# A change to a kernel

A Trainium2 kernel in raw Bass. Each change is traced through the code before it is run; then its result is given, and at the end why.

## The inputs

From the reference program:

~~~python
D_MODEL = 1024
BATCH = 1
SEQ = 256
DEPTH = 2
DEC_BATCH = 8
DEC_SEQ = 1
PAST_LEN = 2048
PAGE_SIZE = 128
RWKV_HEADS = 8
RWKV_HEAD_DIM = 64
RWKV_WIDTH = RWKV_HEADS * RWKV_HEAD_DIM
DECAY_LORA = 64
ICLR_LORA = 64
GATE_LORA = 128
GN_EPS = 64e-5
MLA_HEADS = 8
QK_NOPE_DIM = 64
QK_ROPE_DIM = 32
V_HEAD_DIM = 64
MLA_WIDTH = MLA_HEADS * V_HEAD_DIM
Q_LORA = 256
KV_LORA = 128
ROPE_THETA = 10000.0
MLA_SCALE = (QK_NOPE_DIM + QK_ROPE_DIM) ** -0.5
Q_BLOCK = 128
RWKV_PROJ = 3 * RWKV_WIDTH + DECAY_LORA + ICLR_LORA + GATE_LORA
MLA_PROJ = Q_LORA + KV_LORA + QK_ROPE_DIM
IN_PROJ = RWKV_PROJ + MLA_PROJ
MIX_WIDTH = RWKV_WIDTH + MLA_WIDTH
N_MEM = 256
MEM_HEADS = 4
MEM_HEAD_DIM = D_MODEL // MEM_HEADS
D_FF = 2816
RMS_EPS = 1e-6
kernel_name = 'hymba_rwkv7_mla_macaron_step'
~~~

The reference program's inputs, by name, type and shape:

~~~text
x_prompt: float32 [1, 256, 1024]
x_sample: float32 [8, 1, 1024]
cache_ckv: float32 [2, 160, 128, 128]
cache_krope: float32 [2, 160, 128, 32]
state_wkv: float32 [2, 8, 8, 64, 64]
state_shift: float32 [2, 8, 1792]
cache_mem_k: float32 [2, 8, 256, 4, 256]
cache_mem_v: float32 [2, 8, 256, 4, 256]
page_table: int32 [8, 16]
mem_prompt: float32 [1, 256, 1024]
norm_ffn1: float32 [2, 1024]
ffn1_w_gate: float32 [2, 1024, 2816]
ffn1_w_up: float32 [2, 1024, 2816]
ffn1_w_down: float32 [2, 2816, 1024]
norm_mix: float32 [2, 1024]
w_in: float32 [2, 1024, 2208]
shift_mu: float32 [2, 1792]
rwkv_w0: float32 [2, 512]
rwkv_w_up: float32 [2, 64, 512]
rwkv_a0: float32 [2, 512]
rwkv_a_up: float32 [2, 64, 512]
rwkv_g_up: float32 [2, 128, 512]
rwkv_k_k: float32 [2, 512]
rwkv_k_a: float32 [2, 512]
rwkv_r_k: float32 [2, 8, 64]
rwkv_gn_w: float32 [2, 512]
rwkv_gn_b: float32 [2, 512]
mla_q_norm: float32 [2, 256]
mla_w_uq: float32 [2, 256, 768]
mla_kv_norm: float32 [2, 128]
mla_w_uk: float32 [2, 128, 8, 64]
mla_w_uv: float32 [2, 128, 8, 64]
w_out: float32 [2, 1024, 1024]
norm_cross: float32 [2, 1024]
norm_mem: float32 [2, 1024]
mem_w_q: float32 [2, 1024, 1024]
mem_w_k: float32 [2, 1024, 1024]
mem_w_v: float32 [2, 1024, 1024]
mem_w_o: float32 [2, 1024, 1024]
norm_ffn2: float32 [2, 1024]
ffn2_w_gate: float32 [2, 1024, 2816]
ffn2_w_up: float32 [2, 1024, 2816]
ffn2_w_down: float32 [2, 2816, 1024]
norm_final: float32 [1024]
~~~

## The kernel

This version passes the check below. Parts that the changes do not touch are left out, as marked.

~~~python
from contextlib import ExitStack
import numpy as np
import concourse.bass as bass
from concourse import mybir
ALU = mybir.AluOpType
ACT = mybir.ActivationFunctionType
AX = mybir.AxisListType
F32 = mybir.dt.float32
I32 = mybir.dt.int32
P = 128
DEPTH, D, SEQ, NS = 2, 1024, 256, 8
NT = SEQ + NS
KD = D // P
FF = 2816
KF = FF // P
HT = NT // 2
KH = KD // 2
PAIRS = KD // 2
PARTS = (4, 4, 3)
NU, NC3 = KF, 3 * PAIRS
# ... lines 21 to 29 left out
CHUNK = 64
LEVELS = 6
MH, MD, NM = 4, 256, 256
MLA_SCALE = (NOPE + ROPE) ** -0.5
MEM_SCALE = MD ** -0.5
# ... lines 35 to 37 left out
VEC = {}
# ... lines 39 to 42 left out
NV = sum(t for _, t in VEC.values())
# ... lines 44 to 48 left out
NC_ = sum(t for _, t in CON.values())
# ... lines 50 to 66 left out
UNITS = [(0, 0, 4), (0, 4, 4)] + [(1, h, 2) for h in range(0, H, 2)]
class Signal:
    def __init__(self, name, sem, total, where, unit):
        self.name, self.sem, self.unit, self.where = name, sem, unit, where
        self.base, self.per = total
        self.count = {"before": 0, "layer": 0, "after": 0}
    def by(self, instruction, times=1):
        instruction.then_inc(self.sem, self.unit)
        self.count[self.where["phase"]] += times
    def grant(self, engine):
        engine.sem_inc(self.sem, self.unit)
        self.count["before"] += 1
    def at(self, k):
        phase = self.where["phase"]
        if phase == "before":
            return self.sem, self.unit * k
        if phase == "after":
            return self.sem, self.unit * (self.base + DEPTH * self.per + k)
        return self.sem, self.where["layer"] * (self.unit * self.per) + (k + self.base) * self.unit
class Milestone:
    def __init__(self, shared, places):
        self.shared, self.known, self.places = shared, places, []
    def by(self, instruction):
        self.shared.by(instruction)
        self.places.append(self.shared.count["layer"])
    def at(self, k):
        places = self.places if len(self.places) >= k else self.known
        return self.shared.at(places[k - 1] if places else 1)
# ... lines 95 to 105 left out
class Chain:
    def __init__(self, engine, done):
        self.engine, self.done = engine, done
    def __call__(self, instruction, signal=None):
        signal = signal or self.done
        signal.by(instruction)
        events = len(signal.places) if isinstance(signal, Milestone) else signal.count[signal.where["phase"]]
        self.engine.wait_ge(*signal.at(events))
class Region:
    def __init__(self, tensor, start, end):
        self.tensor, self.at, self.end = tensor, start, end
# ... lines 117 to 126 left out
def build(nc, t, totals):
    ctx = ExitStack()
    where = {"phase": "before", "layer": 0}
    signals, milestones = {}, {}
    def signal(name):
        if name in MILESTONE_OF:
            if name not in milestones:
                milestones[name] = Milestone(signal(MILESTONE_OF[name]), totals.get(name, []))
            return milestones[name]
        if name not in signals:
            unit = 16 if "loaded" in name or "spread" in name or "stored" in name else 1
            signals[name] = Signal(name, ctx.enter_context(nc.semaphore(name)), totals.get(name, (0, 0)), where, unit)
        return signals[name]
    def sbuf(name, shape, dtype=F32):
        return ctx.enter_context(nc.sbuf_tensor(name, shape, dtype))
    with ctx:
        ctx.enter_context(nc.allow_non_contiguous_dma("small strided pieces"))
        bank = [ctx.enter_context(nc.psum_tensor(f"bank{i}", [P, 512], F32)) for i in range(8)]
        con = sbuf("con", [P, NC_])
        vectors = sbuf("vectors", [P, DEPTH * NV + KD])
        vec = sbuf("vec", [P, NV])
        ones = sbuf("ones", [P, P])
        xT = sbuf("xT", [P, KD, NT])
        hT = sbuf("hT", [P, KD, NT])
        sq = sbuf("sq", [P, KD, NT])
        rstd = sbuf("rstd", [P, NT])
        next_gain = sbuf("next_gain", [P, KD])
        ring_a = sbuf("ring_a", [P, 2, 2, KD, P])
# ... lines 155 to 158 left out
        spare = sbuf("spare", [P, 1])
        page_table = sbuf("page_table", [1, NS * JS], I32)
        ARENA = 25140
        arena = sbuf("arena", [P, ARENA])
# ... lines 163 to 168 left out
        def v(name, k=0):
            at, _ = VEC[name]
# ... lines 171 to 176 left out
        squares, mem_squares, mem_r = sq[:, 2, :], sq[:, 3, :], sq[:, 4, 0:NM]
        r = Region(arena, 0, ARENA)
        hidden = r.take(KF, NT)
        silu = r.take(2, NT)
        hidden_t = r.take(KF // 2, 4, HT)
        sums = [r.take(3, KH * P) for _ in range(2)]
# ... lines 183 to 209 left out
        h_t = r.take(4, KH, HT)
# ... lines 211 to 257 left out
        kk = r.take(NJ, NT)
# ... lines 259 to 261 left out
        S = r.take(32, HD)
# ... lines 263 to 273 left out
        gate, bonus = w1, small[:, 0:NJ * NT].rearrange("p (j t) -> p j t", j=NJ)
# ... lines 275 to 285 left out
        def load_page(engine, loaded, layer, b, j, at, times=1):
# ... lines 287 to 303 left out
        unit_slots = far_units + [ring_a[:, u].rearrange("p g k n -> p (g k n)") for u in range(2)]
        down_all = ring_b[:].rearrange("p u k n -> p (u k n)")
        down_at = [4 * P * sum(PARTS[:c]) for c in range(4)]
        down_slots = [down_all[:, down_at[c]:down_at[c + 1]] for c in range(3)]
        product = [(bank[3 * u], bank[3 * u + 1], bank[3 * u + 2]) for u in range(2)]
        scratch = sq[:, 3:KD, :].rearrange("p k n -> p (k n)")
        left = [scratch[:, 660 * u:660 * u + 2 * HT] for u in range(2)]
        right = [scratch[:, 660 * u + 2 * HT:660 * u + 660] for u in range(2)]
        first_product, crossed = scratch[:, 660:660 + HT], scratch[:, 660 + HT:660 + 3 * HT]
        def quarter(slot, i, j):
            n = slot.shape[1] // 4
            return slot[:, n * (2 * i + j):n * (2 * i + j) + n]
        def tile_of(part, k):
            return part[:, P * k:P * k + P]
        def halves(ap):
            return ap[:, 0:HT], ap[:, HT:NT]
# ... lines 320 to 328 left out
        def mm(out, lhsT, rhs, start=True, stop=True):
            return nc.tensor.matmul(out, lhsT, rhs, start=start, stop=stop)
# ... lines 331 to 333 left out
        def wait_apart(engine, *waits):
            for s, value in waits:
                engine.wait_ge(s, value)
            if engine.engine in kept:
                engine.reg_alu(kept[engine.engine], kept[engine.engine], 16 * 3, ALU.bitwise_and)
# ... lines 339 to 344 stand in the diff
        @block.sync
        def _(sp):
            where["phase"] = "before"
            loaded = signal("inputs_loaded")
# ... lines 349 to 357 stand in the diff
                with sp.Fori(0, NU // 4) as i:
                    for n in range(4):
                        sp.wait_ge(*signal("unit_used").at(NU * f - 1 + 4 * i + n))
                        signal(f"unit_loaded{n}").by(sp.dma_start(
                            unit_slots[n], gu[layer, 4 * i + n + 2].rearrange("p g k n -> p (g k n)")), NU // 4)
                sp.wait_ge(loaded.sem, 16 * 3)
                for m in range(PAIRS):
                    for n in range(3):
                        sp.wait_ge(*signal("part_used").at(NC3 * f + max(0, 3 * (m - 1) + n + 1)))
# ... lines 367 to 378 left out
            def blocks(layer):
                for n in range(C_BLOCKS):
                    if n == C_OUT:
                        for b in range(2, NS):
                            sp.wait_ge(*(signal("pv_ready").at(b - 3) if b > 3 else signal("proj_ready").at(18)))
                            sp.sem_inc(signal("record_free").sem, 1)
                            _, numbers = nc.values_load_multi_w_load_instructions(
# ... lines 386 to 389 left out
                        sp.wait_ge(*signal("pv_ready").at(7))
                        sp.sem_inc(signal("record_free").sem, 1)
                    if n != C_EARLY:
                        m, slot, _ = place(n)
                        sp.wait_ge(*(used(m - C_SLOTS) if m >= C_SLOTS else signal("cross_ready").at(0)))
                        signal(f"block_loaded{slot}").by(
                            sp.dma_start(ring_c[:, slot], t["blocks"][layer, n]))
                    if n == C_OUT + 1:
                        sp.wait_ge(*signal("operands_ready").at(2))
                        for b in range(2):
                            signal(f"mem_k_loaded{b}").by(
                                sp.dma_start(mem_slot(b), t["mem_k"][layer, b].rearrange("p a b -> p (a b)")))
            where["phase"] = "layer"
            with sp.Fori(0, DEPTH) as layer:
                where["layer"] = layer
# ... lines 405 to 410 stand in the diff
                sp.wait_ge(*signal(name).at(done))
                signal("y_stored").by(sp.dma_start(t["y"][:, a:b, :], hT[:, a:b, :]))
            sp.wait_ge(*signal("y_stored").at(3))
        @block.gpsimd
        def _(pool):
# ... lines 416 to 421 stand in the diff
                where["layer"] = layer
                wait_apart(pool, signal("mix_added").at(0),
                           signal("cross_added").at(0))
                wait_apart(pool, signal("unit_used").at(3))
# ... lines 426 to 433 left out
                for b in range(2, NS):
# ... lines 435 to 437 left out
                    _, numbers = nc.values_load_multi_w_load_instructions(
# ... lines 439 to 463 left out
                wait_apart(pool, (signal("constants_loaded").sem, 16))
# ... lines 465 to 509 left out
            for k in range(5, KD):
                signal("final_share").by(nc.gpsimd.tensor_tensor(hT[:, k, :], hT[:, k, :], rstd[:], ALU.mult))
        @block.tensor
# ... lines 513 to 518 stand in the diff
            def ffn(f):
                def multiply(out, weights, operands, start=True, stop=True, ready=None):
                    for k, rhs in enumerate(operands):
                        for name, at in (ready or {}).get(k, ()):
                            pe.wait_ge(*signal(name).at(at))
                        last = nc.tensor.matmul(out, tile_of(weights, k), rhs, start=start and k == 0,
                                                stop=stop and k == len(operands) - 1, skip_group_check=True)
                    return last
                def h_half(j, half):
# ... lines 528 to 570 stand in the diff
                    d = 3 * m + c
                    s3, s2, s4 = (sums[(e + c) % 2][:, kind, 0:PARTS[c] * P] for kind in range(3))
                    first, last = c == 0, c == 2
# ... lines 574 to 578 left out
                    pe.wait_ge(*signal(f"down_loaded{c}").at(PAIRS * f + m + 1))
                    pe.wait_ge(*signal("hidden_ready").at(NU * f + 2 * (qs[-1] + 1)))
                    multiply(x[:, 0:HT], quarter(w, 0, 0), h(0, 0), first, last)
                    pe.wait_ge(*signal("part_sums_begun").at(NC3 * f + d + 1))
                    multiply(y[:, 0:HT], quarter(w, 1, 0), ht(0), first, last)
                    multiply(x[:, HT:2 * HT], quarter(w, 0, 1), h(1, 0), False, last)
                    pe.wait_ge(*signal("part_sums_ready").at(NC3 * f + d + 1))
                    multiply(x[:, 2 * HT:3 * HT], s2, ht(2), False, last)
# ... lines 587 to 601 stand in the diff
                        if e:
                            pe.wait_ge(*signal("unit_read").at(NU * f + NU))
                        pe.wait_ge(*signal("pair_read").at(PAIRS * f + 2 * i + e - 1))
                        for c in range(3):
                            part(2 * i + e, e, c, PAIRS // 2)
            def block_of(n):
# ... lines 608 to 610 left out
                _, slot, k = place(n)
                pe.wait_ge(*signal(f"block_loaded{slot}").at(k))
                return ring_c[:, slot, :]
            def project(first, tile, n, rhs, ready, width=NT, h=None):
# ... lines 615 to 618 left out
                for k in range(KD):
                    if h is not None and tile == 0:
                        pe.wait_ge(*signal("h_ready").at(h + k + 1))
# ... lines 622 to 624 left out
            def gate(n):
# ... lines 626 to 642 left out
            def mixing():
                pe.wait_ge(signal("constants_loaded").sem, 16)
                pe.wait_ge(*signal("pair_read").at(PAIRS - 1))
                w = block_of(C_IN).rearrange("p (u k n) -> p u k n", u=2, k=KD)
                for ks in (range(0, 6), range(6, KD)):
                    for n in range(2):
                        for k in ks:
                            if n == 0:
                                pe.wait_ge(*signal("h_ready").at(k + 1))
                            last = nc.tensor.matmul(bank[n][:, 0:NT], w[:, n, k, :], hT[:, k, :], start=k == 0,
# ... lines 653 to 660 stand in the diff
                    project(C_IN, n, n % 4, hT, "proj_ready")
                    if n == 5:
                        pe.wait_ge(*signal("mla_sq_ready").at(2))
# ... lines 664 to 719 left out
            def attention():
                def prompt_scores(u):
                    qt, h0, nh = UNITS[u]
# ... lines 723 to 737 left out
                def prompt_values(u):
# ... lines 739 to 745 left out
                    else:
                        two = rhs.rearrange("p (h k q) -> p h k q", h=2, k=2)
# ... lines 748 to 1066 left out
            def cross():
                for n in range(KD):
                    if n >= 4:
                        pe.wait_ge(*signal("mq_out").at(n - 3))
                    if n == 5:
                        pe.wait_ge(*signal("squares_added").at(2 * KD))
                        sum_squares(memory=True)
                    project(C_Q, n, n % 4, hx, "mq_ready", h=KD)
                    if n == 0:
                        pe.wait_ge(*signal("squares_added").at(KD))
# ... lines 1077 to 1172 left out
                for n in range(KD):
                    if n >= 4:
                        pe.wait_ge(*signal("cross_added").at(n - 3))
# ... lines 1176 to 1186 left out
                rwkv()
                mix_out()
                cross()
                ffn(1)
# ... lines 1191 to 1197 stand in the diff
            def run(out, in_, func=ACT.Copy, done=None, **more):
                chain(nc.scalar.activation(out, in_, func, **more), signal(done) if done else None)
            def root(ap):
                k = signal("root_ready").count[where["phase"]] + 1
                act.wait_ge(*signal("inverse_ready").at(k))
                run(ap, ap, ACT.Sqrt, "root_ready")
            def root_of_norm(width=NT):
                run(spare[:, 0:1], spare[:, 0:1], ACT.Sqrt)
                root(rstd[:, 0:width])
            def ffn(f):
                def copies(u, n, which, times=1):
                    a, c, bd = product[u]
                    for k, out, in_ in ((1, left[u][:, 0:HT], a[:, 0:HT]), (2, right[u][:, 2 * HT:3 * HT], c[:, 0:HT]),
                                        (3, left[u][:, HT:2 * HT], a[:, 0:HT]), (4, right[u][:, 0:2 * HT], bd[:, 0:2 * HT])):
                        if k in which:
                            act.wait_ge(*signal(f"product{k}_ready").at(NU * f + n + 1))
                            signal(f"copied{k}").by(nc.scalar.activation(out, in_, ACT.Copy), times)
# ... lines 1215 to 1234 stand in the diff
                    ACT.Square, "mla_sq_ready")
                run(sq[:, QT, :], ckv, ACT.Square, "mla_sq_ready")
                root(mla_r[:, 0, :])
                root(mla_r[:, 1, :])
# ... lines 1239 to 1276 left out
                def latents(u):
                    qt, h0, nh = UNITS[u]
# ... lines 1279 to 1294 left out
                def gate_rows(first):
                    act.wait_ge(*signal("gate_up").at(first // 2 + 1))
# ... lines 1297 to 1330 left out
            def rwkv():
# ... lines 1332 to 1334 left out
                def tokens(first, n):
                    for e in range(first, first + n):
                        act.wait_ge(*signal("tok_turned").at(e + 1))
                        if e < 8:
                            T, kind, b = turns[e]
# ... lines 1340 to 1376 left out
            def cross():
                root_of_norm()
                root(mem_r)
                def rows(n):
                    return m_rows[:, 2 * n:2 * n + 2, :].rearrange("p b m -> p (b m)")
                def exponentials(u):
                    act.wait_ge(*signal("m_max_ready").at(u + 1))
                    for i in range(2):
                        cols = slice(i * NM, i * NM + NM)
                        run(m_prob[:, u, cols], bank[SCORE_BANKS[u]][:, cols], ACT.Exp, "m_exp_ready" if i else None,
                            scale=MEM_SCALE, bias=m_st[:, 2 + u, i:i + 1], accum_out=m_st[:, 6, 2 * u + i:2 * u + i + 1])
# ... lines 1388 to 1418 left out
                for k in range(KD):
                    act.wait_ge(*signal("mo_ready").at(k + 1))
                    run(o[:, k, 0:SEQ], bank[SCORE_BANKS[k % 4]][:, 0:SEQ], done="mo_out")
                    if k >= 4:
                        n = k - 4
                        act.wait_ge(*signal("mo_turned").at(n + 1))
                        for b in range(2):
                            run(o[:, :, SEQ + 2 * n + b].rearrange("p (h t) -> p t h", t=2),
                                bank[(2, 3, 6, 7)[n]][:, 256 * b:256 * b + 256].rearrange(
# ... lines 1428 to 1438 stand in the diff
                where["layer"] = layer
                ffn(0)
                root_of_norm()
# ... lines 1442 to 1448 left out
        def _(dve):
# ... lines 1450 to 1452 left out
            def tt(out, a, b, op, done=None):
                chain(nc.vector.tensor_tensor(out, a, b, op), out_of(done))
# ... lines 1455 to 1469 left out
            def over(ap, *shape):
                return ap.rearrange("p (o n) -> p o n", o=1).broadcast_to(list(shape))
# ... lines 1472 to 1479 left out
            def stats(n, out, width=NT, into=6):
                dve.wait_ge(*signal("sumsq_ready").at(n))
                ts(out, bank[into][:, 0:width], 1.0 / D, ALU.mult, RMS_EPS, ALU.add)
                root_of_inverse(out)
            def add_square(src, into, part):
# ... lines 1485 to 1550 stand in the diff
                    dve.wait_ge(*signal("first_copied").at(PAIRS * f + m + 1))
                    tt(y[:, 0:NT].rearrange("p (a t) -> p a t", a=2), over(first_product, P, 2, HT),
                       one[:, HT:3 * HT].rearrange("p (a t) -> p a t", a=2), ALU.add)
                    tt(crossed.rearrange("p (a t) -> p a t", a=2), over(y[:, HT:NT], P, 2, HT),
                       two[:, 0:2 * HT].rearrange("p (a t) -> p a t", a=2), ALU.add)
                    tt(y[:, HT:3 * HT], crossed, three[:, 0:2 * HT], ALU.add)
                    tt(y[:, 3 * HT:4 * HT], crossed[:, HT:2 * HT], two[:, 0:HT], ALU.add, "pair_read")
# ... lines 1558 to 1602 stand in the diff
                add_pair(PAIRS - 1)
            def mixing():
                dve.wait_ge(signal("constants_loaded").sem, 16)
# ... lines 1606 to 1655 left out
                def sums(j):
# ... lines 1657 to 1672 left out
                for g in range(4):
                    rows = slice(32 * g, 32 * g + 32)
# ... lines 1675 to 1677 left out
                def row_maxima(u):
                    qt, _, nh = UNITS[u]
# ... lines 1680 to 1691 left out
                def normalise(u):
                    qt, _, nh = UNITS[u]
# ... lines 1694 to 1826 left out
            def rwkv():
# ... lines 1828 to 1861 left out
                def begin(T):
                    dve.wait_ge(*signal("at_ready").at(T + 1))
                    for o in range(2):
                        tt(X[T][:, NJ * o:NJ * o + NJ, :], bank[4 * T + 2 + o][:, 0:256].rearrange("p (j n) -> p j n", j=NJ),
                           over(c("neg0"), P, NJ, CHUNK), ALU.mult, "at_out" if o else None)
                    tt(X[T], X[T], over(c("eye"), P, H, CHUNK), ALU.add, "x_out")
# ... lines 1868 to 1894 left out
                for n in range(4):
                    T, cc = n // 2, n % 2
                    rows = slice(CHUNK * cc, CHUNK * cc + CHUNK)
# ... lines 1898 to 1933 left out
            def cross():
# ... lines 1935 to 1937 left out
                for n in range(KD):
# ... lines 1939 to 1943 left out
                    if n == 4:
                        dve.wait_ge(*signal("sumsq_ready").at(4))
# ... lines 1946 to 1980 left out
                clear(squares)
                for n in range(KD):
                    dve.wait_ge(*signal("cross_ready").at(n + 1))
# ... lines 1984 to 1992 stand in the diff
            chain(nc.vector.memset(ones[:], 1.0), signal("ones_ready"))
            dve.wait_ge(*signal("inputs_loaded").at(3))
# ... lines 1995 to 2026 stand in the diff
            where["phase"] = "after"
            stats(1, rstd[:])
            for k in range(KD):
# ... lines 2030 to 2033 left out
def lay_out_constants():
    con = np.zeros((P, NC_), np.float32)
    def put(name, a):
        at, n = CON[name]
# ... lines 2038 to 2071 left out
def kernel(**inputs):
# ... lines 2073 to 2076 left out
    def cols(w, n):
        _, k, m = w.shape
        return w.reshape(L, k // P, P, m // n, n).transpose(0, 3, 2, 1, 4)
    def rows(v):
        return v.reshape(L, -1, P).transpose(0, 2, 1)
    arrays = {"constants": lay_out_constants()}
    for f in ("ffn1", "ffn2"):
        arrays[f"{f}_gu"] = np.stack([cols(a[f"{f}_w_gate"], P), cols(a[f"{f}_w_up"], P)], 3)
        down = cols(a[f"{f}_w_down"], P).reshape(L, PAIRS, 2, P, KF // 2, 2, P).transpose(0, 1, 3, 2, 5, 4, 6)
# ... lines 2086 to 2091 stand in the diff
                          + [w_in[:, :, j * P:j * P + P] for j in MIXED], 2)
    def pairs(w):
        t = cols(w, P)
        return t.reshape(L, t.shape[1] // 2, 2, P, KD, P).transpose(0, 1, 3, 2, 4, 5).reshape(L, -1, P, 2 * D)
# ... lines 2096 to 2118 left out
    arrays = {k: np.ascontiguousarray(v) for k, v in arrays.items()}
# ... lines 2120 to 2123 left out
    for _ in range(2):
# ... lines 2125 to 2141 left out
    return tuple(np.ascontiguousarray(o) for o in out)
~~~

## The check

Each version is built for the chip and then run in the instruction-level simulator with its race detector on. The run must end, and the outputs must be finite and agree with the reference within bounds. A version can fail by a data race, a semaphore race, a deadlock, NaN or inf, wrong values, a read of memory that it has not written, or a refusal by the build. The simulator fills memory that was never written with NaN and refuses most reads of bytes that still belong to an earlier tile.

## Change 1, to the kernel above

~~~diff
--- before.py
+++ after.py
@@ -339,6 +339,10 @@
         def keep_register(engine):
             kept[engine.engine] = engine.alloc_register("kept")
             engine.reg_mov(kept[engine.engine], 16 * 3)
+        def stage(engine, layer, name):
+            again = engine.alloc_register(name)
+            engine.reg_alu(again, layer, 0, ALU.add)
+            where["layer"] = engine.snap(again, min_val=0, max_val=DEPTH - 1)
         def use_register(engine):
             engine.wait_ge(signal("inputs_loaded").sem, engine.snap(kept[engine.engine]))
         block = ctx.enter_context(nc.Block())
@@ -349,9 +353,10 @@
             loaded.by(sp.dma_start(vectors[:], t["vectors"]))
             loaded.by(sp.dma_start(xT[:], t["x"]))
             loaded.by(sp.dma_start(page_table[:], t["page_table"]))
+            signal("unit_loaded2").by(sp.dma_start(unit_slots[2], t["ffn1_gu"][0, 0].rearrange("p g k n -> p (g k n)")))
             def ffn(f, layer):
                 gu, down = t[f"ffn{f + 1}_gu"], t[f"ffn{f + 1}_down"]
-                for n in range(2):
+                for n in range(1 - f, 2):
                     sp.wait_ge(*signal("unit_used").at(NU * f))
                     signal(f"unit_loaded{2 + n}").by(sp.dma_start(
                         unit_slots[2 + n], gu[layer, n].rearrange("p g k n -> p (g k n)")))
@@ -405,6 +410,9 @@
                 ffn(0, layer)
                 blocks(layer)
                 ffn(1, layer)
+                sp.wait_ge(*signal("unit_used").at(2 * NU))
+                signal("unit_loaded2").by(sp.dma_start(
+                    unit_slots[2], t["ffn1_gu"][layer, NU].rearrange("p g k n -> p (g k n)")))
             sp.sem_inc(signal("record_free").sem, 1)
             where["phase"] = "after"
             for name, done, a, b in (("final_ready", 3, 0, 3), ("final_share", 3, 5, 8), ("final_ready", 5, 3, 5)):
@@ -416,6 +424,9 @@
             chain = Chain(pool, signal("pool_step"))
             stored = signal("stored")
             where["phase"] = "before"
+            pool.wait_ge(*signal("unit_loaded2").at(1))
+            pool.wait_ge(*signal("product1_ready").at(1))
+            signal("constants_loaded").by(pool.dma_start(con[:], t["constants"]))
             where["phase"] = "layer"
             keep_register(pool)
             with pool.Fori(0, DEPTH) as layer:
@@ -513,6 +524,10 @@
         def _(pe):
             def sum_squares(into=6, memory=False):
                 signal("sumsq_ready").by(mm(bank[into][:, 0:NT], ones[:], mem_squares if memory else squares))
+            def sum_rows(into=6):
+                for n, rows in enumerate((squares, sq[:, 0, :], sq[:, 1, :])):
+                    last = mm(bank[into][:, 0:NT], ones[:], rows, n == 0, n == 2)
+                signal("sumsq_ready").by(last)
             def keep_warm(times, n=7):
                 for _ in range(times):
                     mm(bank[n][:, 0:NT], ones[:], con[:, 0:NT])
@@ -528,43 +543,67 @@
                     return [halves(hT[:, KH * j + k, :])[half] for k in range(KH)]
                 def h_sum(kind):
                     return [h_t[:, kind, k, :] for k in range(KH)]
-                def unit(slot, u, n, loads, times=1, first=False):
+                def unit(slot, u, n, loads, times=1):
                     a, c, bd = product[u]
                     w = unit_slots[slot]
                     s3, s2, s4 = (sums[u][:, kind, :] for kind in range(3))
-                    h0, t0 = 24 if f else 0, KD if f else 0
-                    pe.wait_ge(*signal(f"unit_loaded{slot}").at(loads))
-                    if not first:
-                        pe.wait_ge(*signal("unit_read").at(NU * f + n - 1))
-                    signal("product1_ready").by(multiply(a[:, 0:HT], quarter(w, 0, 0), h_half(0, 0),
-                                         ready={k: [("h_ready", h0 + k + 1 - KD)] for k in range(KH)} if first == 1 else None),
-                                times)
-                    pe.wait_ge(*signal("unit_sums_begun").at(NU * f + n + 1))
-                    if first == 1 and f:
+                    at = NU * f + n + 1
+                    def p1(ready=None):
+                        pe.wait_ge(*signal(f"unit_loaded{slot}").at(loads))
+                        signal("product1_ready").by(multiply(a[:, 0:HT], quarter(w, 0, 0), h_half(0, 0), ready=ready), times)
+                    def p5(ready=None):
+                        pe.wait_ge(*signal("unit_sums_begun").at(at - 1))
+                        signal("product2_ready").by(multiply(c[:, 0:HT], quarter(w, 1, 0), h_sum(0), ready=ready), times)
+                    def p2(ready=None):
+                        multiply(bd[:, 0:HT], quarter(w, 0, 1), h_half(1, 0), ready=ready)
+                    def p6():
+                        pe.wait_ge(*signal("unit_sums_ready").at(at - 1))
+                        pe.wait_ge(*signal("copied1").at(at))
+                        signal("product3_ready").by(multiply(a[:, 0:HT], s2, h_sum(2), start=False), times)
+                    def p4():
+                        signal("product4_ready").by(multiply(bd[:, HT:NT], quarter(w, 1, 1), h_sum(3)), times)
+                    def p3():
+                        pe.wait_ge(*signal("copied2").at(at))
+                        signal("product5_ready").by(multiply(c[:, 0:HT], s4, h_half(1, 1), start=False), times)
+                    def p7():
+                        pe.wait_ge(*signal("copied3").at(at))
+                        signal("unit_used").by(multiply(a[:, 0:HT], s3, h_sum(1), start=False), times)
+                    return p1, p5, p2, p6, p4, p3, p7
+                def begin():
+                    h0, t0 = 24 if f else 0, 4 if f else 0
+                    one = unit(2, 0, 0, (NU // 4 + 1) * f)
+                    two = unit(3, 1, 1, (NU // 4 + 1) * f + 1)
+                    if f:
+                        pe.wait_ge(*signal("cross_added").at(5))
+                    else:
+                        pe.wait_ge(*signal("pair_read").at(-1))
+                    p1, p5, p2, p6, p4, p3, p7 = one
+                    p1({k: [("h_ready", h0 + k + 1 - KD)] for k in range(KH)})
+                    if f:
                         pe.wait_ge(*signal("cross_added").at(6))
-                    signal("product2_ready").by(multiply(c[:, 0:HT], quarter(w, 1, 0), h_sum(0),
-                                         ready={k: [("t_ready", t0 + k + 1 - KD)] for k in range(KH)} if first == 1 else None),
-                                times)
-                    if first == 1:
-                        for k in range(KH, KD):
-                            pe.wait_ge(*signal("h_ready").at(h0 + k + 1 - KD))
-                    last = multiply(bd[:, 0:HT], quarter(w, 0, 1), h_half(1, 0))
-                    if first == 1:
-                        for k in range(KH, KD):
-                            pe.wait_ge(*signal("t_ready").at(t0 + k + 1 - KD))
-                    pe.wait_ge(*signal("unit_sums_ready").at(NU * f + n + 1))
-                    pe.wait_ge(*signal("copied2").at(NU * f + n + 1))
-                    signal("product3_ready").by(multiply(a[:, 0:HT], s2, h_sum(2), start=False), times)
-                    if first == 1:
-                        if f:
-                            pe.wait_ge(*signal("squares_added").at(3 * KD))
-                        else:
-                            pe.wait_ge(*signal("part_added").at(0))
+                    p5({k: [("t_ready", t0 + k // 2 + 1 - 4)] for k in (0, 2)})
+                    if f:
+                        pe.wait_ge(*signal("cross_added").at(8))
+                    else:
+                        pe.wait_ge(*signal("pair_read").at(0))
+                    two[0]()
+                    p2({k: [("h_ready", h0 + KH + k + 1 - KD)] for k in range(KH)})
+                    pe.wait_ge(*signal("unit_sums_ready").at(NU * f))
+                    p3()
+                    if f:
+                        pe.wait_ge(*signal("squares_added").at(3 * KD))
                         sum_squares()
-                    signal("product4_ready").by(multiply(bd[:, HT:NT], quarter(w, 1, 1), h_sum(3)), times)
-                    signal("product5_ready").by(multiply(c[:, 0:HT], s4, h_half(1, 1), start=False), times)
-                    pe.wait_ge(*signal("copied3").at(NU * f + n + 1))
-                    signal("unit_used").by(multiply(a[:, 0:HT], s3, h_sum(1), start=False), times)
+                    else:
+                        pe.wait_ge(*signal("part_added").at(0))
+                        pe.wait_ge(*signal("last_squared").at(0))
+                        sum_rows()
+                    for k in range(2):
+                        pe.wait_ge(*signal("t_ready").at(t0 + k - 1))
+                    p6()
+                    p4()
+                    p7()
+                    for product_of in two[1:]:
+                        product_of()
                 def part(m, e, c, times):
                     x, y, z = product[e]
                     w = down_slots[c]
@@ -587,15 +626,13 @@
                     multiply(y[:, HT:2 * HT], s3, ht(1), False, last)
                     multiply(z[:, 0:HT], s4, h(1, 1), first, last)
                     signal("part_used").by(multiply(z[:, HT:2 * HT], quarter(w, 1, 1), ht(3), False, last), times)
-                if f:
-                    pe.wait_ge(*signal("cross_added").at(5))
-                else:
-                    pe.wait_ge(*signal("pair_read").at(-1))
-                for n in range(2):
-                    unit(2 + n, n, n, (NU // 4 + 1) * f + 1, first=n + 1)
+                begin()
                 with pe.Fori(0, NU // 4) as i:
                     for n in range(4):
-                        unit(n, n % 2, 4 * i + n + 2, (NU // 4 + n // 2) * f + i + 1 + n // 2, NU // 4)
+                        pe.wait_ge(*signal("unit_read").at(NU * f + 4 * i + n + 1))
+                        for product_of in unit(n, n % 2, 4 * i + n + 2,
+                                               (NU // 4 + n // 2) * f + i + 1 + n // 3, NU // 4):
+                            product_of()
                 wait_apart(pe, signal("unit_read").at(NU * f + NU - 1))
                 with pe.Fori(0, PAIRS // 2) as i:
                     for e in range(2):
@@ -653,8 +690,9 @@
                                                     stop=k == KD - 1, skip_group_check=True)
                         if ks.stop == KD:
                             signal("proj_ready").by(last)
-                pe.wait_ge(*signal("part_added").at(PAIRS))
-                sum_squares()
+                pe.wait_ge(*signal("part_added").at(PAIRS - 1))
+                pe.wait_ge(*signal("last_squared").at(1))
+                sum_rows()
                 for n in range(2, 18):
                     if n >= 4:
                         pe.wait_ge(*signal("proj_out").at(n - 3))
@@ -1191,7 +1229,8 @@
             use_register(pe)
             where["phase"] = "after"
             pe.wait_ge(*signal("part_added").at(0))
-            sum_squares()
+            pe.wait_ge(*signal("last_squared").at(0))
+            sum_rows()
         @block.scalar
         def _(act):
             chain = Chain(act, signal("act_step"))
@@ -1215,20 +1254,27 @@
                 def gated(u, n, times=1):
                     act.wait_ge(*signal("gate_scaled").at(NU * f + n + 1))
                     signal("silu_ready").by(nc.scalar.activation(silu[:, u, :], silu[:, u, :], ACT.Silu), times)
-                copies(0, 0, (1, 2))
-                root_of_norm()
-                copies(0, 0, (3, 4))
+                run(spare[:, 0:1], spare[:, 0:1], ACT.Sqrt)
+                copies(0, 0, (1, 2, 3, 4))
+                root(rstd[:, 0:NT])
+                run(spare[:, 0:1], spare[:, 0:1], ACT.Silu)
+                copies(1, 1, (1,))
                 gated(0, 0)
-                copies(1, 1, (1, 2, 3, 4))
-                gated(1, 1)
+                copies(1, 1, (2, 3, 4))
+                wait_apart(act, signal("product4_ready").at(NU * f + 2))
                 with act.Fori(0, NU // 4) as i:
                     for n in range(4):
-                        copies(n % 2, 4 * i + n + 2, (1, 2, 3, 4), NU // 4)
-                        gated(n % 2, 4 * i + n + 2, NU // 4)
+                        copies(n % 2, 4 * i + n + 2, (1,), NU // 4)
+                        gated((n + 1) % 2, 4 * i + n + 1, NU // 4)
+                        copies(n % 2, 4 * i + n + 2, (2, 3, 4), NU // 4)
+                gated(1, NU - 1)
                 for m in range(PAIRS):
                     act.wait_ge(*signal("part_used").at(NC3 * f + 3 * m + 3))
                     act.wait_ge(*signal("pair_read").at(PAIRS * f + m))
                     signal("first_copied").by(nc.scalar.activation(first_product, product[m % 2][0][:, 0:HT], ACT.Copy))
+                act.wait_ge(*signal("last_added").at(f + 1))
+                signal("last_squared").by(nc.scalar.activation(
+                    sq[:, 0:2, :].rearrange("p a n -> p (a n)"), xT[:, KD - 2:KD, :].rearrange("p a n -> p (a n)"), ACT.Square))
             def mixing():
                 act.wait_ge(*signal("proj_out").at(3))
                 run(sq[:, 0:QT, :].rearrange("p a b -> p (a b)"), cq.rearrange("p a b -> p (a b)"),
@@ -1428,11 +1474,11 @@
                                     "p (t h x) -> p t h x", t=2, h=MH)[:, :, :, 0], done="mo_out" if b else None)
             where["phase"] = "before"
             act.wait_ge(*signal("inputs_loaded").at(3))
+            for k in range(KH, KD):
+                run(hT[:, k, :], xT[:, k, :], ACT.Copy, "h_scaled", scale=vectors[:, k:k + 1])
             run(sq[:].rearrange("p k n -> p (k n)"), xT[:].rearrange("p k n -> p (k n)"), ACT.Square, "x_squared")
             act.wait_ge(*signal("ones_ready").at(1))
             run(spare[:], ones[:, 0:1])
-            act.wait_ge(*signal("unit_loaded2").at(1))
-            signal("constants_loaded").by(act.dma_start(con[:], t["constants"]))
             act.wait_ge(*signal("part_added").at(1))
             where["phase"] = "layer"
             with act.Fori(0, DEPTH) as layer:
@@ -1485,66 +1531,62 @@
                 n = src.shape[-1]
                 tt(sq[:, part, 0:n], src, src, ALU.mult)
                 tt(into[:, 0:n], into[:, 0:n], sq[:, part, 0:n], ALU.add, "squares_added")
-            class Looped:
-                def __init__(self, per=0, i=0, times=1):
-                    self.base, self.per, self.i, self.times, self.n = signal("dve_step").count["layer"], per, i, times, 0
-                def __call__(self, out, x, y, op, done=None, at=None):
-                    self.n += done is None
-                    signal(done or "dve_step").by(nc.vector.tensor_tensor(out, x, y, op), self.times)
-                    dve.wait_ge(*(signal(done).at(at) if done else
-                                  signal("dve_step").at(self.base + self.per * self.i + self.n)))
-            def weight_sums(w, s, what, at, run):
+            def weight_sums(w, s, what):
                 s3, s2, s4 = s
-                run(s3, quarter(w, 0, 0), quarter(w, 1, 0), ALU.subtract)
-                run(quarter(w, 1, 0), quarter(w, 1, 0), quarter(w, 1, 1), ALU.add, f"{what}_sums_begun", at)
-                run(s2, quarter(w, 1, 0), quarter(w, 0, 0), ALU.subtract)
-                run(s4, quarter(w, 0, 1), s2, ALU.subtract, f"{what}_sums_ready", at)
-            def unit_sums(f, n, slot, u, loads, run):
-                dve.wait_ge(*signal(f"unit_loaded{slot}").at(loads))
+                tt(s3, quarter(w, 0, 0), quarter(w, 1, 0), ALU.subtract)
+                tt(quarter(w, 1, 0), quarter(w, 1, 0), quarter(w, 1, 1), ALU.add, f"{what}_sums_begun")
+                tt(s2, quarter(w, 1, 0), quarter(w, 0, 0), ALU.subtract)
+                tt(s4, quarter(w, 0, 1), s2, ALU.subtract, f"{what}_sums_ready")
+            def unit_sums(f, n):
+                slot, u = (n + 2) % 4, n % 2
+                loads = (NU // 4 + 1) * f + (n + 2) // 4 if slot > 1 else NU // 4 * f + (n + 2) // 4
+                dve.wait_ge(*signal(f"unit_loaded{slot}").at(loads + (slot == 3)))
                 dve.wait_ge(*signal("unit_used").at(NU * f + n - 1))
-                weight_sums(unit_slots[slot], [sums[u][:, kind, :] for kind in range(3)], "unit", NU * f + n + 1, run)
-            def token_sums(k, what, of, done):
-                kk = k % KH
-                lo, hi = halves(what[:, k, :])
-                t1, t3, t2, t4 = (of[:, kind, kk, :] for kind in range(4))
-                if k < KH:
+                weight_sums(unit_slots[slot], [sums[u][:, kind, :] for kind in range(3)], "unit")
+            def token_sums(m, what, of, done):
+                ks = slice(2 * (m % 2), 2 * (m % 2) + 2)
+                lo, hi = what[:, 2 * m:2 * m + 2, 0:HT], what[:, 2 * m:2 * m + 2, HT:NT]
+                t1, t3, t2, t4 = (of[:, kind, ks, :] for kind in range(4))
+                if m < 2:
                     tt(t1, hi, lo, ALU.subtract, done)
                 else:
-                    tt(t3, hi, what[:, kk, HT:NT], ALU.subtract)
+                    tt(t3, hi, what[:, ks, HT:NT], ALU.subtract)
                     tt(t2, hi, t1, ALU.subtract)
                     tt(t4, lo, t2, ALU.subtract, done)
             def ffn(f, gain):
-                def part_sums(d, run):
+                def part_sums(d):
                     c = d % 3
                     if d < 2:
                         dve.wait_ge(*signal("unit_used").at(NU * f + NU - 1 + d))
                     else:
                         dve.wait_ge(*signal("part_used").at(NC3 * f + d - 1))
                     dve.wait_ge(*signal(f"down_loaded{c}").at(PAIRS * f + d // 3 + 1))
-                    weight_sums(down_slots[c], [sums[d % 2][:, kind, 0:PARTS[c] * P] for kind in range(3)],
-                                "part", NC3 * f + d + 1, run)
-                def joined(u, n, q, run):
+                    weight_sums(down_slots[c], [sums[d % 2][:, kind, 0:PARTS[c] * P] for kind in range(3)], "part")
+                def joined(n):
+                    u, q = n % 2, n // 2
                     a, c, bd = product[u]
                     at = NU * f + n + 1
-                    gate, up = silu[:, u, :], hidden[:, 2 * q + u, :]
+                    gate, up = silu[:, u, :], hidden[:, n, :]
                     dve.wait_ge(*signal("copied4").at(at))
-                    run(gate[:, 0:HT], left[u][:, 0:HT], right[u][:, 0:HT], ALU.add)
+                    tt(gate[:, 0:HT], left[u][:, 0:HT], right[u][:, 0:HT], ALU.add)
                     dve.wait_ge(*signal("product5_ready").at(at))
-                    run(gate[:, HT:NT], left[u][:, HT:NT], c[:, 0:HT], ALU.add)
-                    run(gate, gate, rstd[:], ALU.mult, "gate_scaled", at)
+                    tt(gate[:, HT:NT], left[u][:, HT:NT], c[:, 0:HT], ALU.add)
+                    tt(gate, gate, rstd[:], ALU.mult, "gate_scaled")
                     dve.wait_ge(*signal("unit_used").at(at))
-                    run(up.rearrange("p (a t) -> p a t", a=2), right[u][:, HT:3 * HT].rearrange("p (a t) -> p a t", a=2),
-                        over(a[:, 0:HT], P, 2, HT), ALU.add, "unit_read", at)
+                    tt(up.rearrange("p (a t) -> p a t", a=2), right[u][:, HT:3 * HT].rearrange("p (a t) -> p a t", a=2),
+                       over(a[:, 0:HT], P, 2, HT), ALU.add, "unit_read")
                     dve.wait_ge(*signal("silu_ready").at(at))
-                    run(up, up, gate, ALU.mult)
+                    tt(up, up, gate, ALU.mult)
                     lo, hi = halves(up)
-                    t1, t3, t2, t4 = (hidden_t[:, q, kind, :] for kind in range(4))
+                    t1, t4 = hidden_t[:, q, 0, :], hidden_t[:, q, 3, :]
                     if u == 0:
-                        run(t1, hi, lo, ALU.subtract, "hidden_ready", at)
+                        tt(t1, hi, lo, ALU.subtract, "hidden_ready")
                     else:
-                        run(t3, hi, hidden[:, 2 * q, HT:NT], ALU.subtract)
-                        run(t2, hi, t1, ALU.subtract)
-                        run(t4, lo, t2, ALU.subtract, "hidden_ready", at)
+                        start = 2 * q * NT + HT
+                        apart = KF * NT + 2 * NT + 4 * q * HT - start
+                        both = arena[:, start:start + 2 * apart].rearrange("p (a n) -> p a n", a=2)[:, :, 0:HT]
+                        tt(hidden_t[:, q, 1:3, :], over(hi, P, 2, HT), both, ALU.subtract)
+                        tt(t4, lo, hidden_t[:, q, 2, :], ALU.subtract, "hidden_ready")
                 y = sq[:, 0:2, :].rearrange("p a n -> p (a n)")
                 def join_pair(m):
                     one, two, three = product[m % 2]
@@ -1558,45 +1600,39 @@
                 def add_pair(m):
                     rows = y.rearrange("p (a n) -> p a n", a=2)
                     stt(rows, rows, 0.5, over(rstd[:], P, 2, NT), ALU.mult, ALU.mult)
-                    tt(xT[:, 2 * m:2 * m + 2, :], xT[:, 2 * m:2 * m + 2, :], rows, ALU.add)
+                    tt(xT[:, 2 * m:2 * m + 2, :], xT[:, 2 * m:2 * m + 2, :], rows, ALU.add,
+                       "last_added" if m == PAIRS - 1 else None)
                     for n in (2 * m, 2 * m + 1):
                         ts(hT[:, n, :], xT[:, n, :], gain(n), ALU.mult, done="h_ready")
-                    tt(rows, xT[:, 2 * m:2 * m + 2, :], xT[:, 2 * m:2 * m + 2, :], ALU.mult)
-                    tt(squares, squares, rows[:, 0, :], ALU.add)
-                    tt(squares, squares, rows[:, 1, :], ALU.add, "part_added")
+                    if m < PAIRS - 1:
+                        tt(rows, xT[:, 2 * m:2 * m + 2, :], xT[:, 2 * m:2 * m + 2, :], ALU.mult)
+                        tt(squares, squares, rows[:, 0, :], ALU.add)
+                        tt(squares, squares, rows[:, 1, :], ALU.add, "part_added")
                     if f:
-                        for n in (2 * m, 2 * m + 1):
-                            token_sums(n, hT, h_t, "t_ready")
-                plain = Looped()
-                if f == 0:
-                    unit_sums(f, 0, 2, 0, 1, plain)
+                        token_sums(m, hT, h_t, "t_ready")
+                unit_sums(f, 1)
                 rooted = signal("root_ready").at(signal("inverse_ready").count["layer"] + 1)
                 dve.wait_ge(*signal("sumsq_ready").at(4 * f + 1))
                 ts(rstd[:], bank[6][:, 0:NT], 1.0 / D, ALU.mult, RMS_EPS, ALU.add)
                 chain(nc.vector.reciprocal(rstd[:], rstd[:]), signal("inverse_ready"))
-                plain = Looped()
-                unit_sums(f, 1, 3, 1, (NU // 4 + 1) * f + 1, plain)
                 dve.wait_ge(*rooted)
-                joined(0, 0, 0, plain)
-                wait_apart(dve, signal("hidden_ready").at(NU * f + 1))
-                with dve.Fori(0, NU // 4) as i:
-                    looped = Looped(24, i, NU // 4)
-                    for n in range(4):
-                        unit_sums(f, 4 * i + n + 2, n, n % 2, (NU // 4 + n // 2) * f + i + 1 + n // 2, looped)
-                        joined((n + 1) % 2, 4 * i + n + 1, 2 * i + (n + 1) // 2, looped)
-                assert looped.n == looped.per
-                plain = Looped()
-                part_sums(0, plain)
-                joined(1, NU - 1, KF // 2 - 1, plain)
+                joined(0)
+                for n in range(2, NU):
+                    unit_sums(f, n)
+                    joined(n - 1)
+                part_sums(0)
+                joined(NU - 1)
                 clear(squares)
                 for d in range(NC3):
-                    plain = Looped()
                     m = d // 3 - 1
                     if d % 3 == 0 and d:
                         join_pair(m)
-                        plain = Looped()
                     if d < NC3 - 1:
-                        part_sums(d + 1, plain)
+                        part_sums(d + 1)
+                    elif f:
+                        dve.wait_ge(*signal("unit_loaded2").at(2 * (NU // 4 + 1)))
+                        dve.wait_ge(*signal("part_used").at(NC3 * f + d))
+                        weight_sums(unit_slots[2], [sums[0][:, kind, :] for kind in range(3)], "unit")
                     if d % 3 == 0 and d:
                         add_pair(m)
                 join_pair(PAIRS - 1)
@@ -1984,9 +2020,10 @@
                     tt(xT[:, n, :], xT[:, n, :], bank[n % 4][:, 0:NT], ALU.add, "cross_added")
                     ts(hT[:, n, :], xT[:, n, :], v("ffn2", n), ALU.mult, done="h_ready")
                     add_square(xT[:, n, :], squares, n % 2)
-                    token_sums(n, hT, h_t, "t_ready")
+                    if n % 2:
+                        token_sums(n // 2, hT, h_t, "t_ready")
                     if n == 6:
-                        unit_sums(1, 0, 2, 0, NU // 4 + 2, Looped())
+                        unit_sums(1, 0)
             where["phase"] = "before"
             for n in range(6):
                 clear(bank[n][:])
@@ -1995,32 +2032,43 @@
             keep_register(dve)
             for name in ['pair_read'] * 2 + ['mix_added', 'cross_added']:
                 signal(name).grant(dve)
-            for k in range(KD):
+            for k in range(KH):
                 ts(hT[:, k, :], xT[:, k, :], vectors[:, k:k + 1], ALU.mult, done="h_ready")
-                if k == KH - 1:
-                    tt(h_t[:, 0], hT[:, 0:KH, HT:NT], hT[:, 0:KH, 0:HT], ALU.subtract, "t_ready")
-                    for _ in range(KH - 1):
-                        signal("t_ready").grant(dve)
+            tt(h_t[:, 0], hT[:, 0:KH, HT:NT], hT[:, 0:KH, 0:HT], ALU.subtract, "t_ready")
+            signal("t_ready").grant(dve)
+            dve.wait_ge(*signal("unit_loaded2").at(1))
+            s3, s2, s4 = (sums[0][:, kind, :] for kind in range(3))
+            w = unit_slots[2]
+            tt(s3, quarter(w, 0, 0), quarter(w, 1, 0), ALU.subtract)
+            tt(quarter(w, 1, 0), quarter(w, 1, 0), quarter(w, 1, 1), ALU.add, "unit_sums_begun")
+            dve.wait_ge(*signal("h_scaled").at(KH))
+            for _ in range(KH):
+                signal("h_ready").grant(dve)
             tt(h_t[:, 1], hT[:, KH:KD, HT:NT], hT[:, 0:KH, HT:NT], ALU.subtract)
             tt(h_t[:, 2], hT[:, KH:KD, HT:NT], h_t[:, 0], ALU.subtract)
             tt(h_t[:, 3], hT[:, KH:KD, 0:HT], h_t[:, 2], ALU.subtract, "t_ready")
-            for _ in range(KH - 1):
-                signal("t_ready").grant(dve)
+            signal("t_ready").grant(dve)
+            tt(s2, quarter(w, 1, 0), quarter(w, 0, 0), ALU.subtract)
+            tt(s4, quarter(w, 0, 1), s2, ALU.subtract, "unit_sums_ready")
             dve.wait_ge(*signal("x_squared").at(1))
-            tt(sq[:, 4:6, :], sq[:, 4:6, :], sq[:, 6:8, :], ALU.add)
-            tt(sq[:, 0:2, :], sq[:, 0:2, :], sq[:, 2:4, :], ALU.add)
             tt(sq[:, 0:2, :], sq[:, 0:2, :], sq[:, 4:6, :], ALU.add)
-            tt(squares, sq[:, 0, :], sq[:, 1, :], ALU.add)
+            tt(sq[:, 2:4, :], sq[:, 2:4, :], sq[:, 6:8, :], ALU.add)
+            tt(squares, sq[:, 2, :], sq[:, 3, :], ALU.add)
             signal("part_added").grant(dve)
+            signal("last_squared").grant(dve)
             where["phase"] = "layer"
             with dve.Fori(0, DEPTH) as layer:
                 where["layer"] = layer
                 copy(vec[:], vectors[:, bass.ds(layer * NV, NV)])
                 copy(next_gain[:], vectors[:, bass.ds(layer * NV + NV, KD)])
                 ffn(0, lambda k: v("mix", k))
+                stage(dve, layer, "layer_mixing")
                 mixing()
+                stage(dve, layer, "layer_rwkv")
                 rwkv()
+                stage(dve, layer, "layer_cross")
                 cross()
+                stage(dve, layer, "layer_ffn2")
                 dve.wait_ge(*signal("stored").at(7))
                 ffn(1, lambda k: next_gain[:, k:k + 1])
             use_register(dve)
@@ -2086,6 +2134,7 @@
         ends = np.cumsum((0,) + PARTS)
         arrays[f"{f}_down"] = np.concatenate(
             [down[..., ends[c]:ends[c + 1], :].reshape(L, PAIRS, P, -1) for c in range(3)], 3)
+    arrays["ffn1_gu"] = np.concatenate([arrays["ffn1_gu"], np.roll(arrays["ffn1_gu"][:, 0:1], -1, 0)], 1)
     w_in = a["w_in"]
     q0 = RW * P
     w_in = np.concatenate([w_in[:, :, q0:q0 + QT * P + CL]] + [w_in[:, :, q0 + QT * P + CL:]] * 4
~~~

### Trace

1. The hunks in order.
- `stage`: a new helper, one register copy of the layer index.
- SP: unit 0 of layer 0 goes early into `unit_slots[2]` (`ring_a[:, 0]`). f=0 skips that load, and one load is added at layer end. Semaphore `unit_loaded2`.
- Pool: takes over the `con` load after two waits.
- PE: `sum_rows` over `sq` rows 0, 1 and 2 into bank 6.
- PE: `unit` is split into seven products, reordered in `begin` (banks 0 to 5), with new loop waits.
- PE mixing and "after": `part_added` and `last_squared` waits.
- ACT ffn: `gated` moves one unit later, and the last two rows of `xT` are squared into `sq[:, 0:2]`.
- ACT before: scales `hT[:, 4:8]` and loses the constants load.
- DVE: `Looped` goes, the unit loop is unrolled, `token_sums` works in pairs, `hidden_t` kinds 1 and 2 are written by one op, and the next unit's sums are made at the end of ffn(1).
- DVE cross, before phase and stages.
- Host: `ffn1_gu` gets row NU.

2. `unit_loaded2` and `unit_loaded3`. Slot 2: base 1; per layer 5 (ffn 0 loop) + 1 + 5 (ffn 1) + 1 (end) = 12. PE `one` waits at(6f). For f=0 that is 1, the early load; for f=1 it is 7 = 1+5+1. Loop n=2 waits at(6f+i+1): f=0, i=0 gives 2; i=4 gives 6; f=1, i=0 gives 8. All match. Slot 3 has base 0: begin waits 1 and 7, loop n=3 waits 6f+i+2, giving 2 at the first trip and 6 at the last. Slots 0 and 1 wait 5f+i+1. In DVE `unit_sums`, n=4 gives at(1)=2, n=5 gives 2, n=2 gives 1, n=21 gives 5+1=6. The end wait at(12) gives 13 in layer 0. Counts agree.

3. Is slot 2 free when the end load is issued? SP waits `signal("unit_used").at(2 * NU)`, so every unit product of the layer is complete, unit 20 included. In-loop, unit 4 waits at(1), which unit 0's p7 meets; p7 is the last product of `one`, and matmuls complete in program order by the Trainium skill's TensorE page. Row NU is `np.roll(..., -1, 0)`, so layer 0 holds layer 1's unit 0, as needed. Layer 1 fetches an unused copy of layer 0's unit.

4. Unit sums counts. Base 1. Per layer: units 1..21 (21), cross (1), units 1..21 (21), end (1) = 44. PE waits at(at-1): f=0, n=0 gives 1; n=1 gives 2; f=1, n=0 gives at(22)=23=1+21+1. Good. The end sums write `sums[0]`. Part d=11 uses `sums[1]`, and d=10, the last user of `sums[0]`, is covered by `part_used` at 12f+11. The DVE waits for a DMA there; SP needs only nine parts and 44 units of that ffn before issuing it, and part 11's sums were made at d=10. No cycle.

5. Could the PSUM order in `begin` break? Order: p1 (bank 0), p5 (1), two.p1 (3), p2 (2), p3 (1), sum (6), p6 (0), p4 (2), p7 (0). For f=1, bank 0 is free at `cross_added` 5, bank 1 at 6, and banks 2 and 3 by 8, which precedes both two.p1 and p2. For f=0, pair_read.at(-1) covers banks 0-2 and at(0) covers 3-5. ACT reads bank 0 for copy 1 and p6 waits `copied1`. p3 waits `copied2` before adding to bank 1. p7 waits `copied3`. Copy 4 reads bank 2 after product 4, while p7 writes bank 0. DVE reads bank 1 after product 5, and the next writer waits `unit_read`. Each accumulating product follows the `start` product of its own bank, so the written bits are set.

6. Loop waits. Before unit 4i+n+2, PE waits `unit_read` at 4i+n+1, the join of unit 4i+n, which last used those banks and `left`/`right[u]`. First trip: 1. Last trip (i=4, n=3): 20, before unit 21. ACT overwrites `left[u]` only after product 1 of the new unit, so that wait covers it too.

7. Does the delayed `gated` deadlock? The DVE's joined(n) waits for silu n; ACT first needs product 1 of n+1, which needs unit n-1 read and the load of n+1. Neither needs silu n. For n=0, two.p1 is issued inside `begin`. Counts are 1+20+1=22. ACT does all four copies of unit 0 before root: product 3 needs sums made earlier, and DVE's `unit_sums(f, 1)` precedes its `sumsq_ready` wait without needing ACT. No cycle.

8. `h_ready` and `t_ready`. `t_ready` base is 4 (two ops, two grants), per layer 8 (cross 4, ffn1 4). f=0 waits absolute 1, 2, then 3, 4. f=1 waits 1, 2, 3, 4 past the base, from cross pairs n=1, 3, 5, 7. Operands k=1 and 3 are covered by waits at k=0 and 2. `h_ready` has 4 ops + 4 grants = 8, and the grants follow `h_scaled` at 4. p2 waits 21..24 for f=1. Good.

9. Norm rows. Before: rows 0,1 += rows 4,5; rows 2,3 += rows 6,7; row 2 = 2+3. Rows 0, 1 and 2 then sum all eight squares. In ffn, `squares` holds pairs 0..2 and ACT supplies rows 6 and 7 of xT. `part_added` is 1 + 6 per layer; mixing waits at(3), which is 4 in layer 0. `last_squared` has base 1, per layer 2; at(1) and at(0) match.
Could ACT overwrite `y` while DVE reads it? ACT waits `last_added`, signalled by the op that reads `rows` last; the final pair skips its square. The next ACT write to `sq[:, 0:QT]` waits proj_out(3), after `sum_rows` on PE. Any DVE write to `sq` early in mixing is in omitted lines. The grant and ACT's increments of `last_squared` cannot be confused, since ACT's come after `last_added`.

10. `hidden_t` fused op. start = 528q+132, hidden_t[q,0] sits at 5808+528+528q, so `apart` = 6204 for all q. q=10 ends at 5412+12408=17820, below 25140. Row 0 is hidden[2q] high half, row 1 is t1. Outputs at kinds 1 and 2 are t3 and t2, the old formulas, and t4 follows with a chained wait. Input and output do not overlap, provided `take` packs without gaps; that line is left out.

11. `con` now arrives after product 1; DVE and PE mixing wait 16, and Pool waits too. Product 1 of layer 0 needs nothing from Pool. `begin` does not read `con`. The new SBUF operands are legal: ACT with a [P,1] scale, DVE with two SBUF inputs both starting at partition 0, and a Pool DMA without PSUM. `spare` stays positive through Silu and Sqrt, hence finite.

12. `stage` adds zero to the loop value and snaps the new register, which suits the rule that a register becomes a value through snap. The bounds 0..DEPTH-1 are right. Each name is allocated once in a body. Whether `Fori`'s value is accepted by `reg_alu` is not printed, so a small build risk remains.

13. Weighing: no count or order fails. The riskiest new access is ACT writing `sq[:, 0:2]` over `y`, closed by `act.wait_ge(*signal("last_added").at(f + 1))` before it and `last_squared` before `sum_rows`. The remaining doubt is register handling and omitted mixing lines. The forecast is a pass.

Verdict before the run: it passes the check (chance of passing: 83 in 100).

### Result

The version passed the check. It also gave the right result on a Trainium2 chip.

## Why change 1 passed

A near version failed with a data race:

~~~text
RaceCondition: Single-core race (core 0)
READ(ring_a) without proper synchronization with prior op WRITE(ring_a) that updates unit_loaded3 to 32, but this READ only waited on unit_loaded3 >= 16. The prior op is SDMA packets on HWDGE queue of SP (qSPDynamicHW) engines 0,1,2,3,4,5,6,7,8,9,10,11,12,13,14,15 (#8 on engine 0).
Prior Instruction I-129 :  SP DMACopy out=[dt.float32@ring_a_set+2048:[[4096, 128], [1, 2048]], R64[SP_bcreg0_lo:SP_bcreg0_hi]] in=[dt.float32@in_ffn1_gu_set:R[SP_tmp_127][[2048, 128], [1, 2048]], R64[SP_bcreg0_lo:SP_bcreg0_hi]] queue=qSPDynamicHW mode=Copy oob_is_err=True cce_op=AluOpType.bypass single_packet=False ant_dge_precooked=True  update:S[unit_loaded3]+=16
[cut]
~~~

From that version to this one:

~~~diff
--- before.py
+++ after.py
@@ -632,5 +632,5 @@
                         pe.wait_ge(*signal("unit_read").at(NU * f + 4 * i + n + 1))
                         for product_of in unit(n, n % 2, 4 * i + n + 2,
-                                               (NU // 4 + n // 2) * f + i + 1, NU // 4):
+                                               (NU // 4 + n // 2) * f + i + 1 + n // 3, NU // 4):
                             product_of()
                 wait_apart(pe, signal("unit_read").at(NU * f + NU - 1))
~~~

The count most easily broken is the one PE waits on before reading a unit slot. The early load of `unit_slots[2]` gives `unit_loaded2` a base of one, and `for n in range(1 - f, 2)` skips the first in-layer load. Its loop waits therefore become 6f+i+1. `unit_loaded3` has no base load, so its wait must stay at 6f+i+2. The expression `(NU // 4 + n // 2) * f + i + 1 + n // 3` gives exactly that. The replaced kernel used `n // 2`, when slot 2 also had no base.

The near version lacked `+ n // 3`. At f=0, i=0, n=3 it waited for one load (16). Unit 5's load into the same slot brings the semaphore to 32. Unit 1's earlier load alone satisfies 16, so nothing ordered p1's read after the new write. The message reports this: a READ of `ring_a` "only waited on unit_loaded3 >= 16", against SP's write that "updates unit_loaded3 to 32". It does not name the reader; p1 of unit 5 on PE is likely.

The rule comes from the message and the code's counts. The Trainium skill's DMA page adds that only the full increment shows that the data has landed. The passing version ran correctly on the chip; the near version on a chip is not run.

The trace in hindsight. Step 2 decided it: slot 3 waits "2 at the first trip and 6 at the last", which recounts correctly and is what the near version misses.

One false step. Step 4 says SP needs "44 units of that ffn"; each ffn has NU = 22 units, and 44 is the layer's total, `2 * NU`. The no-cycle finding stands.

Step 10 rested on the left-out `take`, step 9 on omitted mixing lines, step 12 on unprinted handling of the `Fori` value. The build and pass settle that the register form is accepted and that neither omission caused a failure in these runs.

To carry over. When a preload gives one slot's semaphore an extra base count, recount each slot's wait separately on every engine that reads it, at the first and last trip and for both ffn passes.
